# Hybrid transformer layer: recurrent branch, mLSTM heads, gated feed-forward, prompt plus samples

A Trainium2 kernel in raw Bass, and a series of changes to it. Each change is traced through the code, then its result is given.

The sync engine streams weight blocks of 128 output columns into two slots of `stage`, the scalar engine copies each block to `whi`, and the gpsimd engine forms the remainder in `wlo`. The tensor engine multiplies these blocks into two alternating PSUM slots of `ring`, which the scalar and vector engines empty. Recurrent gates, head scores and the sums of `xsq` use further PSUM banks beside `ring`. Running semaphore counts order the work: `w_loaded`, `w_hi` and `w_lo` for weights, `tile_done` and `tile_evicted` for PSUM slots, and one semaphore per further hand-over. Within one engine, `Chain` counts finished instructions, and `st.wait()` holds the engine until they have completed.

## The inputs

The reference program's inputs, by name, type and shape:

~~~text
x_prompt: float32 [1, 512, 1024]
x_sample: float32 [8, 8, 1024]
state_lru_conv: float32 [1, 8, 3, 1024]
state_lru_h: float32 [1, 8, 1024]
state_mlstm_C: float32 [1, 8, 4, 256, 256]
state_mlstm_n: float32 [1, 8, 4, 256]
state_mlstm_m: float32 [1, 8, 4]
state_ffn_conv: float32 [1, 8, 2, 5632]
meta_tokens: float32 [16, 1024]
norm1_g: float32 [1, 1024]
w_in: float32 [1, 1024, 7176]
b_in: float32 [1, 7176]
lru_conv_w: float32 [1, 4, 1024]
lru_conv_b: float32 [1, 1024]
lru_w_r: float32 [1, 16, 64, 64]
lru_b_r: float32 [1, 1024]
lru_w_i: float32 [1, 16, 64, 64]
lru_b_i: float32 [1, 1024]
lru_lambda: float32 [1, 1024]
mlstm_head_g: float32 [1, 1024]
w_branch_a: float32 [1, 1024, 1024]
w_branch_b: float32 [1, 1024, 1024]
w_out: float32 [1, 1024, 1024]
norm2_g: float32 [1, 1024]
w_up: float32 [1, 1024, 5632]
ffn_conv_w: float32 [1, 3, 5632]
ffn_conv_b: float32 [1, 5632]
w_down: float32 [1, 2816, 1024]
final_g: float32 [1024]
~~~

## The kernel

This version passes the check below. Parts that the changes do not touch are left out, as marked.

~~~python
import numpy as np
import concourse.bass as bass
from concourse import mybir
from contextlib import ExitStack
F32 = mybir.dt.float32
F32R = mybir.dt.float32r
ALU = mybir.AluOpType
ACT = mybir.ActivationFunctionType
ds = bass.ds
D = 1024
P = 128
KT = D // P
SEQ, META = 512, 16
TP = SEQ + META
NB, LS = 8, 8
T = TP + NB * LS
HALF = T // 2
TT = -(-T // P)
LAST = T - (TT - 1) * P
TAIL = LAST - NB * LS
NS = NB + 1
HEADS, DH = 4, 256
LW, FW = 4, 3
FF = 2816
UPT = 2 * FF // P
HK = FF // P // 2
BW = 64
EPS = 1e-6
LRU_C = 8.0
LSE_TERMS = 8
NEG = -1.0e30
COL_I = D + 4 * D
COL_F = COL_I + HEADS
COL_GA = COL_F + HEADS
COL_GB = COL_GA + D
C_N1, C_N2, C_BIN, C_BGA, C_BGB, C_CW, C_CB, C_BR, C_BI = 0, 8, 16, 56, 64, 72, 104, 112, 120
C_LAM, C_HG, C_H0 = 128, 136, 144
C_NS, C_FCB = 256, 320
C_FCW = (384, 384 + UPT, 512)
C_LC = (640, 768)
C_FC = 896
NROW = 15
ROWS = [128, 80, 108, 88, 44, 96, 96] + [88] * 8
B_GATE, B_U, B_GA, B_WA, B_HEAD = 0, 1, 9, 17, 25
B_GB = B_HEAD + 8 * HEADS
B_WB = B_GB + 8
B_OUT = B_WB + 8
B_FFN = B_OUT + 8
B_HALF = 2 * HK + 8
B_END = B_FFN + 2 * B_HALF
T_COLS = 0
T_XN = 4
T_GATE = T_XN + 8
T_U = T_GATE + 1
T_GA = T_U + 8
T_LC = T_GA + 8
T_WA = T_LC + 2
T_HEAD0 = T_WA + 8
T_HEAD = T_HEAD0 + 8
HT = 14
T_NOUT = T_HEAD + HT * HEADS
T_WB = T_NOUT + 1
T_OUT = T_WB + 16
T_FFN = T_OUT + 8
T_FC = T_FFN + 2 * B_HALF
T_FIN = T_FC + 6
TB = 4 * T
SLOT = 4 * HK * P
class Chain:
    def __init__(self, eng, sem):
        self.eng, self.sem, self.base, self.n = eng, sem, 0, 0
    def __call__(self, ins):
        ins.then_inc(self.sem, 1)
        self.n += 1
        return ins
    def wait(self):
        self.eng.wait_ge(self.sem, self.base + self.n)
    def link(self, ins):
        self(ins)
        self.wait()
    def loop(self, first, last, per, body):
        start = self.n
        with self.eng.Fori(first, last) as i:
            self.base = start + per * (i - first)
            self.n = 0
            body(i)
            assert self.n == per, (self.n, per)
        self.base, self.n = 0, start + per * (last - first)
def flat(ap):
    return ap.rearrange("p o t -> p (o t)")
def hybrid_layer(nc, a, o):
    w_in, b_in = a["w_in"][0], a["b_in"][0]
    ctx = ExitStack()
    with ctx:
        base = 16512
        def sb(name, shape, off, dt=F32):
            return nc.alloc_sbuf_tensor_at(name, shape, dt, offset=base + off)
        def sem(name):
            return ctx.enter_context(nc.semaphore(name))
# ... lines 100 to 122 left out
        UW = LW - 1 + T
# ... lines 124 to 128 left out
        SB = 6 * TB + 10240
        def head_slot(name, shape, off):
            return [sb(f"{name}{s}", shape, o_h + SB * s + off) for s in range(2)]
# ... lines 132 to 163 left out
        FP = FW - 1 + T
# ... lines 165 to 191 left out
        ring = ctx.enter_context(nc.psum_tensor("ring", [P, 2, 2, 512], F32))
        bank = ctx.enter_context(nc.psum_tensor("bank", [P, 4, 512], F32))
# ... lines 194 to 197 left out
        def rt(s, rows_=slice(0, P)):
            return ring[rows_, s, :, 0:HALF]
        def h2(ap):
            return ap.rearrange("p (h t) -> p h t", h=2)
        def h2o(ap):
            return ap.rearrange("p o (h t) -> p (o h) t", h=2)
# ... lines 204 to 208 left out
        const_done, gate_zero, sq_done, x_scaled, xn_hi = (
            sem("const_done"), sem("gate_zero"), sem("sq_done"), sem("x_scaled"), sem("xn_hi"))
        rms_done = sem("rms_done")
        gate_raw, gate_abs, gate_exp, gates_ready = (
            sem("gate_raw"), sem("gate_abs"), sem("gate_exp"), sem("gates_ready"))
        bd_in = [sem("bd_in0"), sem("bd_in1")]
        bd_zero, conv_done, lru_ps, lru_act, lru_q, lru_sq, lru_h, lru_hi, lru_lo = (
            sem("bd_zero"), sem("conv_done"), sem("lru_ps"), sem("lru_act"), sem("lru_q"),
            sem("lru_sq"), sem("lru_h"), sem("lru_hi"), sem("lru_lo"))
        c_in = [sem(f"c_in{n}") for n in range(4)]
        c_out = [sem(f"c_out{n}") for n in range(4)]
        cp_out = sem("cp_out")
        arg_part = sem("arg_part")
        scores, arg_done, w_done, p_done = sem("scores"), sem("arg_done"), sem("w_done"), sem("p_done")
        qe_done, kw_done, y_done, y_evicted, z_done, z_evicted = (
            sem("qe_done"), sem("kw_done"), sem("y_done"), sem("y_evicted"), sem("z_done"),
            sem("z_evicted"))
        hn_done, hsq_done, hrms_done, head_done = (
            sem("hn_done"), sem("hsq_done"), sem("hrms_done"), sem("head_done"))
        hb_hi, hb_lo, m_done, m_hi, m_lo = (
            sem("hb_hi"), sem("hb_lo"), sem("m_done"), sem("m_hi"), sem("m_lo"))
        xsq_done, ssum_part, x2_hi, x2_lo, frms, rbc_done = (
            sem("xsq_done"), sem("ssum_part"), sem("x2_hi"), sem("x2_lo"),
            sem("frms"), sem("rbc_done"))
        gate_conv, gelu_done, prod_done, g_hi, g_lo = (
# ... lines 234 to 239 left out
        def half_lo(h):
            return HK * h
        block = ctx.enter_context(nc.Block())
        @block.sync
        def _(sp):
            def kview(w, kt_):
                return w.rearrange("(k p) m -> p k m", p=P)
            def load(b, slot, src, c0, k0=0, kn=KT):
                sp.dma_start(stage[:, slot, 0:kn * P].rearrange("p (k m) -> p k m", m=P),
                             src.rearrange("(k p) m -> p k m", p=P)[:, k0:k0 + kn, c0]
                             ).then_inc(w_loaded[slot], 16)
            def stream(b0, src, c0):
                def pair(i):
                    for j in range(2):
                        b = b0 + 2 * i + j
                        sp.wait_ge(w_lo, b - 1)
                        load(b, (b0 + j) % 2, src, ds(c0 + 256 * i + 128 * j, P))
                with sp.Fori(0, 4) as i:
                    pair(i)
            xp, xs, meta = a["x_prompt"][0], a["x_sample"].rearrange("b l d -> (b l) d"), a["meta_tokens"]
            def load_x(dst, sems):
                sp.dma_start(dst[0:META, 0], meta).then_inc(sems[0], 16)
                sp.dma_start(dst[META:P, 0], xp[0:P - META]).then_inc(sems[0], 16)
                sp.dma_start(dst[:, 1:TT - 1], xp[P - META:P - META + 3 * P].rearrange("(i p) d -> p i d", p=P)
                             ).then_inc(sems[1], 16)
                sp.dma_start(dst[0:TAIL, TT - 1], xp[SEQ - TAIL:SEQ]).then_inc(sems[2], 16)
                sp.dma_start(dst[TAIL:LAST, TT - 1], xs).then_inc(sems[2], 16)
# ... lines 267 to 270 left out
                sp.dma_start(g0[:, :, at:at + HEADS],
                             w_in.rearrange("(k p) m -> p k m", p=P)[:, :, c0:c0 + HEADS]
                             ).then_inc(w_loaded[0], 16)
            load(1, 1, w_in, slice(0, P))
            sp.wait_ge(w_lo, 1)
            load(2, 0, w_in, slice(P, 2 * P))
            with sp.Fori(1, 4) as i:
                for j in range(2):
                    b = B_U + 2 * i + j
                    sp.wait_ge(w_lo, b - 1)
                    load(b, (B_U + j) % 2, w_in, ds(256 * i + 128 * j, P))
            sp.wait_ge(bd_zero, 1)
            with sp.Fori(0, 4) as i:
                for j in range(2):
                    b = B_GA + 2 * i + j
                    sp.wait_ge(w_lo, b - 1)
                    load(b, (B_GA + j) % 2, w_in, ds(COL_GA + 256 * i + 128 * j, P))
                    sp.wait_ge(lru_ps, 2 * i)
                    for g, w in enumerate((a["lru_w_r"][0], a["lru_w_i"][0])):
                        for hf in range(2):
                            sp.dma_start(bd[BW * hf:BW * hf + BW, j, g, BW * hf:BW * hf + BW],
                                         w[ds(4 * i + 2 * j + hf, 1)].rearrange("o c d -> (o c) d")
                                         ).then_inc(bd_in[j], 16)
            stream(B_WA, a["w_branch_a"][0], 0)
            sp.wait_ge(tile_evicted, T_LC + 2)
            sp.dma_start(o["p_lru_conv"][0, 0], conv_out[0:3, :]).then_inc(lru_out, 16)
            sp.dma_start(o["s_lru_conv"][0].rearrange("b j c -> (b j) c"), conv_out[3:27, :]).then_inc(lru_out, 16)
            sp.dma_start(o["p_lru_h"].rearrange("l b (f c) -> (l b f) c", c=P), h_out[0:8, :]).then_inc(lru_out, 16)
            sp.dma_start(o["s_lru_h"].rearrange("l b (f c) -> (l b f) c", c=P), h_out[8:72, :]).then_inc(lru_out, 16)
            def head_load(n):
                b = B_HEAD + n
                if n < 8 * HEADS:
                    h, part, j = n // 8, n % 8 // 2, n % 2
                    c0 = D * (1 + part) + DH * h + P * j
                else:
                    c0 = COL_GB + P * (n - 8 * HEADS)
                sp.wait_ge(w_lo, b - 1)
                load(b, b % 2, w_in, slice(c0, c0 + P))
            def c_load(n):
                if n >= 4:
                    sp.wait_ge(c_out[n % 4], 16 * (n // 4))
                sp.dma_start(cs[:, n % 4], a["state_mlstm_C"][0, n % NB, n // NB].rearrange("(i p) v -> p i v", p=P)
                             ).then_inc(c_in[n % 4], 16)
            def c_store(n):
                sp.wait_ge(z_evicted, 13 * (n // NB) + 5 + n % NB + 1)
                sp.dma_start(o["s_mlstm_C"][0, n % NB, n // NB].rearrange("(i p) v -> p i v", p=P), cs[:, n % 4]
                             ).then_inc(c_out[n % 4], 16)
# ... lines 318 to 321 left out
            with nc.allow_non_contiguous_dma(reason="32 single values"):
                sp.dma_start(o["s_mlstm_m"][0].rearrange("b h -> h b"), mout[:, 1:NS]).then_inc(m_out, 16)
            sp.wait_ge(tile_done, T_WA + 8)
            for n in range(4):
                c_load(n)
# ... lines 327 to 376 left out
            for n in range(6):
                sp.wait_ge(tile_evicted, T_FC + n + 1)
                w_ = min(D, 2 * FF - D * n)
                sp.dma_start(o["p_ffn_conv"][0, 0, :, D * n:D * n + w_], fout[0:2, n % 2, 0:w_]).then_inc(f_out[n % 2], 16)
                sp.dma_start(o["s_ffn_conv"][0].rearrange("b j c -> (b j) c")[:, D * n:D * n + w_],
                             fout[2:18, n % 2, 0:w_]).then_inc(f_out[n % 2], 16)
            yp, ys = o["y_prompt"][0], o["y_sample"].rearrange("b l d -> (b l) d")
            for i in range(TT):
# ... lines 385 to 388 left out
                elif i < TT - 1:
                    sp.dma_start(yp[P * i - META:P * i - META + P], y[:, i % 2]).then_inc(s, 16)
                else:
                    sp.dma_start(yp[SEQ - TAIL:SEQ], y[0:TAIL, i % 2]).then_inc(s, 16)
                    sp.dma_start(ys, y[TAIL:LAST, i % 2]).then_inc(s, 16)
            for s, n in ((lru_out, 4), (m_out, 2), (cp_out, 4), (n_out, 2), (f_out[0], 6), (f_out[1], 6),
                         (y_out[0], 4), (y_out[1], 2)):
                sp.wait_ge(s, 16 * n)
        @block.gpsimd
        def _(pool):
            st = Chain(pool, pool_step)
            pool.memset(stage[:, 0, 0:D], 0.0).then_inc(gate_zero, 1)
            st.link(pool.memset(ident[:, :], 0.0))
            st.link(pool.memset(sel[:, :, :], 0.0))
            st.link(pool.memset(mask[:, :, :], 0.0))
            st.link(pool.memset(misc[:, :], 1.0))
            st.wait()
            st.link(pool.memset(eps, EPS))
            pool.memset(ones[:, :], 1.0).then_inc(const_done, 1)
            pool.wait_ge(const_done, 1)
            st.link(pool.affine_select(out=ident[:, :], in_=ident[:, :], compare_op=ALU.not_equal, fill=1.0, base=0,
                                  pattern=[[-1, P]], channel_multiplier=1))
            for g in range(4):
                rr = slice(32 * g, 32 * g + HEADS)
                st.link(pool.affine_select(out=sel[rr, :, :], in_=sel[rr, :, :], compare_op=ALU.not_equal, fill=1.0,
                                      base=0, pattern=[[-1, HEADS], [0, P]], channel_multiplier=1))
            st.link(pool.affine_select(out=mask[:, :, :], in_=mask[:, :, :], compare_op=ALU.is_ge, fill=NEG, base=0,
                                  pattern=[[0, 2], [1, P]], channel_multiplier=-1))
            st.wait()
            for b in range(NB):
                c0 = TAIL + LS * b
                m = mask[:, 1, c0:c0 + LS]
                st.link(pool.affine_select(out=m, in_=m, compare_op=ALU.is_ge, fill=NEG, base=-c0,
                                      pattern=[[0, LS]], channel_multiplier=1))
            st.wait()
            pool.memset(bd[:, :, :, :], 0.0).then_inc(bd_zero, 1)
            pool.wait_ge(bd_zero, 1)
            st.wait()
            pool.memset(misc[:, 200:201], 0.0).then_inc(const_done, 1)
            def lo(b, slot, n):
                pool.wait_ge(w_hi, b + 1)
                pool.tensor_tensor(wlo[:, slot, 0:n], stage[:, slot, 0:n], whi[:, slot, 0:n].bitcast(F32),
                                   ALU.subtract).then_inc(w_lo, 1)
            def los(b0, n, size):
                with pool.Fori(0, n // 2) as i:
                    for j in range(2):
                        lo(b0 + 2 * i + j, (b0 + j) % 2, size)
            lo(0, 0, D)
            los(1, B_FFN - 1, D)
            for h in range(2):
                b0 = B_FFN + B_HALF * h
                los(b0, 2 * HK, D)
                los(b0 + 2 * HK, 8, HK * P)
        @block.scalar
        def _(act):
            st = Chain(act, act_step)
            def aview(ap):
                return ap.rearrange("(r c) -> r c", c=P)
            for rtile, r0, src in (
# ... lines 448 to 461 left out
                act.dma_start(rows[r0:r0 + src.shape[0], rtile], src).then_inc(rows_in, 16)
            act.wait_ge(const_done, 2)
            act.dma_start(gbias[:, 0:1], b_in[COL_I:COL_F].rearrange("(h o) -> h o", o=1)).then_inc(gate_rows_in, 16)
            act.dma_start(gbias[:, 1:2], b_in[COL_F:COL_GA].rearrange("(h o) -> h o", o=1)).then_inc(gate_rows_in, 16)
            with nc.allow_non_contiguous_dma(reason="32 single values"):
                act.dma_start(mst, a["state_mlstm_m"][0].rearrange("b h -> h b")).then_inc(gate_rows_in, 16)
            def hi(b, slot, n, t, loaded):
                act.wait_ge(w_loaded[slot], loaded)
                if t is not None:
                    act.wait_ge(tile_done, t)
                act.activation(whi[:, slot, 0:n], stage[:, slot, 0:n], ACT.Copy).then_inc(w_hi, 1)
            def loads_of(b):
                return 16 * (b // 2 + 1) + 16 * (1 - b % 2)
            def past():
                act.wait_ge(const_done, 1)
            def evict(t, out, in_, func, **kw_):
                act.wait_ge(tile_evicted, t)
                act.wait_ge(tile_done, t + 1)
                if not isinstance(t, int):
                    past()
                act.activation(out, in_, func, **kw_).then_inc(tile_evicted, 1)
            act.wait_ge(const_done, 1)
            for i in range(TT):
                n = P if i < TT - 1 else LAST
                if i != 2 and i != 3:
                    act.wait_ge(x_in[min(i, 1) if i < 4 else 2], 32 if i in (0, 4) else 16)
                if i:
                    st.wait()
                st(act.activation(sq_tok[0:n, :], x_tok[0:n, i], ACT.Square, accum_out=ss[0:n, i:i + 1]))
                st.wait()
                act.activation(rms[0:n, i:i + 1], ss[0:n, i:i + 1], ACT.Sqrt, scale=1.0 / D,
                               bias=eps[0:n]).then_inc(rms_done, 1)
            for g in range(4):
                act.wait_ge(tile_done, T_COLS + g + 1)
                ms = range(4 * g, min(4 * g + 4, NROW))
                for m in ms:
                    ins = act.activation(cols[:, P * m:P * m + ROWS[m]],
                                         wide[g % 2][:, P * (m % 4):P * (m % 4) + ROWS[m]], ACT.Copy)
                    if m < ms[-1]:
                        st(ins)
                    else:
                        ins.then_inc(tile_evicted, 1)
            hi(0, 0, D, None, 32)
            for f in range(8):
                t = T_XN + f
                act.wait_ge(tile_done, t + 1)
                act.activation(xh[:, f], wide[t % 2][:, 0:T], ACT.Copy, scale=cols[:, C_N1 + f:C_N1 + f + 1]
                               ).then_inc(xn_hi, 1)
            hi(1, 1, D, None, 16)
            t = T_GATE
            act.wait_ge(gate_rows_in, 48)
            act.wait_ge(tile_done, t + 1)
            st(act.activation(h2(gs[:, 0, :]), rt(t % 2, slice(0, HEADS)), ACT.Identity, bias=gbias[:, 0:1]))
            act.wait_ge(tile_evicted, t)
            act.activation(h2(gs[:, 1, :]), rt(t % 2, slice(32, 32 + HEADS)), ACT.Copy).then_inc(tile_evicted, 1)
            act.wait_ge(gate_abs, 1)
            act.activation(gs[:, 2, :], gs[:, 2, :], ACT.Exp, scale=-1.0).then_inc(gate_exp, 1)
            act.wait_ge(gate_abs, 2)
            act.activation(lam[0], lam[0], ACT.Exp, scale=-1.0).then_inc(gate_exp, 1)
            def u_pair(i):
                for j in range(2):
                    b, t = B_U + 2 * i + j, T_U + 2 * i + j
                    s = (B_U + j + 1) % 2
                    hi(b + 1, s, D, t, 16 * i + loads_of(B_U + j + 1))
                    evict(t, h2o(u[:, ds(2 * i + j, 1), LW - 1:UW]), rt((T_U + j) % 2), ACT.Identity,
                          bias=cols[:, ds(2 * i + (C_BIN + j), 1)])
            with act.Fori(0, 4) as i:
                u_pair(i)
            def ga_pair(i):
                for j in range(2):
                    b, t = B_GA + 2 * i + j, T_GA + 2 * i + j
                    f = 2 * i + j
                    s = (B_GA + j + 1) % 2
                    hi(b + 1, s, D, t, 16 * i + loads_of(B_GA + j + 1))
                    evict(t, h2o(merged[:, ds(f, 1), :]), rt((T_GA + j) % 2), ACT.Sigmoid,
                          bias=cols[:, ds(f + C_BGA, 1)])
                    act.wait_ge(lru_ps, f + 1)
                    past()
                    st(act.activation(h2(ri[:, j, 0]), bank[:, 0:2, 0:HALF], ACT.Sigmoid,
                                      bias=cols[:, ds(f + C_BR, 1)]))
                    act.activation(h2(ri[:, j, 1]), bank[:, 2:4, 0:HALF], ACT.Sigmoid,
                                   bias=cols[:, ds(f + C_BI, 1)]).then_inc(lru_act, 1)
                    st.wait()
                    past()
                    st(act.activation(th[:, j], ri[:, j, 0], ACT.Tanh, scale=negc_at(f)))
                    act.activation(flat(u[:, ds(f, 1), 0:T]), ri[:, j, 0], ACT.Exp, scale=negc_at(f)
                                   ).then_inc(lru_act, 1)
                    act.wait_ge(lru_q, f + 1)
                    act.activation(th[:, j], th[:, j], ACT.Sqrt, scale=-1.0).then_inc(lru_sq, 1)
                    act.wait_ge(lru_h, f + 1)
                    past()
                    act.activation(flat(hh[:, ds(f, 1), :]), flat(uc[:, ds(f, 1), :]), ACT.Copy).then_inc(lru_hi, 1)
            def negc_at(f):
                return negc[:, ds(f, 1)]
# ... lines 556 to 582 left out
            for h in range(HEADS):
# ... lines 584 to 588 left out
                for m in range(3):
                    t = t0 + 2 + m
                    w2 = wide[t % 2].rearrange("p (c w d) -> p c w d", w=2, d=DH)
                    act.wait_ge(tile_done, t + 1)
                    if m < 2:
                        st(act.activation(kt[s][:, 2 * m:2 * m + 2], w2[:, :, 0], ACT.Copy))
                        act.wait_ge(tile_evicted, t)
                        act.activation(vt[s][:, 2 * m:2 * m + 2], w2[:, :, 1], ACT.Copy).then_inc(tile_evicted, 1)
                    else:
                        st(act.activation(kt[s][0:LAST, 4], w2[0:LAST, 0, 0], ACT.Copy))
                        act.wait_ge(tile_evicted, t)
                        act.activation(vt[s][0:LAST, 4], w2[0:LAST, 0, 1], ACT.Copy).then_inc(tile_evicted, 1)
                for c in range(TT):
                    n, L = 5 * h + c, P if c < 4 else LAST
# ... lines 603 to 617 left out
            for f in range(8):
                act.activation(xh[:, f], hb[:, f], ACT.Copy).then_inc(hb_hi, 1)
            def wb_pair(i):
                for j in range(2):
                    b, t, f = B_WB + 2 * i + j, T_WB + 4 * i + 2 * j, 2 * i + j
                    hi(b + 1, (B_WB + j + 1) % 2, D, t, 16 * i + loads_of(B_WB + j + 1))
                    act.wait_ge(m_done, f + 1)
                    past()
                    act.activation(flat(mh[:, ds(f, 1), :]), flat(merged[:, ds(f, 1), :]), ACT.Copy).then_inc(m_hi, 1)
                    evict(t + 1, flat(resid[:, ds(f, 1), :]), wide[(T_WB + 1) % 2][:, 0:T], ACT.Copy)
            with act.Fori(0, 4) as i:
                wb_pair(i)
            act.wait_ge(m_lo, 8)
            def out_pair(i):
                for j in range(2):
                    b, t, f = B_OUT + 2 * i + j, T_OUT + 2 * i + j, 2 * i + j
                    hi(b + 1, (B_OUT + j + 1) % 2, D, t, 16 * i + loads_of(B_OUT + j + 1))
                    act.wait_ge(ssum_part, 2 * i)
                    act.wait_ge(tile_evicted, t + 1)
                    past()
                    act.activation(flat(xh[:, ds(f, 1), :]), flat(resid[:, ds(f, 1), :]), ACT.Copy,
                                   scale=cols[:, ds(f + C_N2, 1)]).then_inc(x2_hi, 1)
                    act.activation(xsq[:, j], flat(resid[:, ds(f, 1), :]), ACT.Square).then_inc(xsq_done, 1)
            with act.Fori(0, 4) as i:
                out_pair(i)
            act.wait_ge(ssum_part, 8)
            act.activation(h2(rbc[:, :]), bank[:, 0:2, 0:HALF], ACT.Sqrt, scale=1.0 / D, bias=eps).then_inc(frms, 1)
            for h in range(2):
                b0, t0 = B_FFN + B_HALF * h, T_FFN + B_HALF * h
                def up_pair(i, last):
                    for j in range(2):
                        b, t = b0 + 2 * i + j, t0 + 2 * i + j
                        n = HK * P if last and j else D
                        hi(b + 1, (b0 + j + 1) % 2, n, t, 16 * i + loads_of(b0 + j + 1))
                    g = HK * h + i
# ... lines 653 to 656 left out
                    act.activation(flat(gh[:, ds(i, 1), :]) if not last else gh[:, i], cv[:, 0], ACT.Copy
                                   ).then_inc(g_hi, 1)
                if h:
                    act.wait_ge(tile_done, t0)
                with act.Fori(0, HK - 1) as i:
                    up_pair(i, False)
# ... lines 663 to 675 left out
            for i in range(TT):
                n, t = P if i < TT - 1 else LAST, T_FIN + i
                act.wait_ge(tile_done, t + 1)
                if i:
                    st.wait()
# ... lines 681 to 686 left out
        def _(dve):
            st = Chain(dve, dve_step)
            stt, ts, tt, cpy = dve.scalar_tensor_tensor, dve.tensor_scalar, dve.tensor_tensor, dve.tensor_copy
            def mul_add(out, in0, scalar, in1, op0=ALU.mult, op1=ALU.add):
                return stt(out=out, in0=in0, scalar=scalar, in1=in1, op0=op0, op1=op1)
# ... lines 692 to 718 left out
            L_ = cols[:, C_LAM:C_LAM + 8]
# ... lines 720 to 759 left out
            def first(ap):
                return ap[:, sam].rearrange("p (b l) -> p b l", l=LS)[:, :, 0]
# ... lines 762 to 766 left out
            M = s4
# ... lines 768 to 773 left out
            A = yy
# ... lines 775 to 827 left out
            for h in range(HEADS):
# ... lines 829 to 835 left out
                for c in range(TT):
                    n, L, c0 = 5 * h + c, P if c < 4 else LAST, P * c
                    X = bx[n % 2]
# ... lines 839 to 849 left out
                    def keys(m):
                        if kap + m >= 2:
                            dve.wait_ge(z_done, kap + m - 1)
                        col = L - 1 if c < 4 else TAIL - 1 + LS * m
                        ts(kw[0:L, (kap + m) % 2], kt[s][0:L, c], w[:, col:col + 1], None, ALU.mult
                           ).then_inc(kw_done, 1)
                    def update(m):
                        dve.wait_ge(z_done, kap + m + 1)
                        Z = bz if (m % 2 == 0) else bx[(n + 1) % 2]
                        if m == 0:
                            C = cpr[:, :, :].rearrange("p i v -> p (i v)")
                        else:
                            nb = NB * h + m - 1
                            C = cs[:, nb % 4].rearrange("p i v -> p (i v)")
# ... lines 864 to 916 left out
            def wb_pair(i):
                for j in range(2):
                    f, t = 2 * i + j, T_WB + 4 * i + 2 * j
                    g_, m_ = gbs[:, ds(f, 1), :], merged[:, ds(f, 1), :]
                    dve.wait_ge(tile_done, t + 1)
                    dve.wait_ge(tile_evicted, t)
                    tt(h2o(g_), rt(T_WB % 2), h2o(g_), ALU.mult).then_inc(tile_evicted, 1)
# ... lines 924 to 933 left out
            def out_pair(i):
                for j in range(2):
                    f, t = 2 * i + j, T_OUT + 2 * i + j
                    r_ = resid[:, ds(f, 1), :]
                    dve.wait_ge(tile_done, t + 1)
                    tt(h2o(r_), rt((T_OUT + j) % 2), h2o(r_), ALU.add).then_inc(tile_evicted, 1)
                    dve.wait_ge(x2_hi, f + 1)
                    mul_add(flat(xl[:, ds(f, 1), :]), flat(r_), cols[:, ds(f + C_N2, 1)],
                            flat(xh[:, ds(f, 1), :]).bitcast(F32), ALU.mult, ALU.subtract).then_inc(x2_lo, 1)
# ... lines 943 to 949 left out
            for h in range(2):
                t0 = T_FFN + B_HALF * h
                def up_pair(i):
                    g = HK * h + i
                    for j in range(2):
                        t = t0 + 2 * i + j
                        ft = i + (HK * h + UPT // 2 * j)
                        U = up[:, j]
                        dve.wait_ge(tile_done, t + 1)
                        tt(h2(U[:, FW - 1:FP]), rt((t0 + j) % 2), h2(rbc[:, :]), ALU.mult).then_inc(tile_evicted, 1)
                        hist = cols[:, C_FC:C_FC + P * NB].rearrange("p (b c) -> p b c", c=P)
                        fs = fsamp[:, j]
                        for m in range(2):
                            st(cpy(fs[:, :, m:m + 1], hist[:, :, ds(ft + UPT * m, 1)]))
                        dve.wait_ge(tile_evicted, t + 1)
                        usm = U[:, FW - 1 + TP:FP].rearrange("p (b l) -> p b l", l=LS)
                        st(cpy(fs[:, :, FW - 1:], usm))
                        fl = flat(flast[:, ds(ft, 1), :])
                        st(cpy(fl[:, 0:2], U[:, TP:TP + 2]))
                        st(cpy(fl[:, 2:18].rearrange("p (b l) -> p b l", l=2), usm[:, :, LS - 2:]))
                        w = [cols[:, ds(ft + C_FCW[m], 1)] for m in range(FW)]
                        bias = cols[:, ds(ft + C_FCB, 1)]
                        cP = cv[:, j, 0:TP]
                        cS = cv[:, j, TP:T].rearrange("p (b l) -> p b l", l=LS)
                        if j == 0:
                            dve.wait_ge(g_hi, g)
                        st(ts(cP, U[:, 0:TP], w[0], bias, ALU.mult, ALU.add))
                        st.wait()
                        st(ts(cS, fs[:, :, 0:LS], w[0], bias, ALU.mult, ALU.add))
                        for m in range(1, FW):
                            st(mul_add(cP, U[:, m:m + TP], w[m], cP))
                            st.wait()
                            ins = mul_add(cS, fs[:, :, m:m + LS], w[m], cS)
                            if m == FW - 1 and j:
                                ins.then_inc(gate_conv, 1)
                            else:
                                st(ins)
                    st.wait()
                    dve.wait_ge(gelu_done, g + 1)
                    tt(cv[:, 0], cv[:, 0], cv[:, 1], ALU.mult).then_inc(prod_done, 1)
                    dve.wait_ge(g_hi, g + 1)
                    tt(flat(gl[:, ds(i, 1), :]), cv[:, 0], flat(gh[:, ds(i, 1), :]).bitcast(F32), ALU.subtract
                       ).then_inc(g_lo, 1)
                if h:
                    dve.wait_ge(tile_done, t0)
                st.loop(0, HK, 2 * (5 + 2 + 4) - 1, up_pair)
                t1 = t0 + 2 * HK
                with dve.Fori(0, 4) as i:
                    for j in range(2):
                        t = t1 + 2 * i + j
                        r_ = resid[:, ds(2 * i + j, 1), :]
                        dve.wait_ge(tile_done, t + 1)
                        tt(h2o(r_), rt((t1 + j) % 2), h2o(r_), ALU.add).then_inc(tile_evicted, 1)
            dve.wait_ge(fg_in, 16)
# ... lines 1004 to 1012 left out
        def _(pe):
            def begin(t):
                if not isinstance(t, int) or t >= 2:
                    pe.wait_ge(tile_evicted, t - 1)
# ... lines 1017 to 1025 left out
            def gemm(b, t, bslot, tslot, kn, xh_, xl_, wait_k=None):
                pe.wait_ge(w_lo, b + 1)
                begin(t)
                split_product(lambda hf: ring[:, tslot, hf, 0:HALF], bslot, kn, xh_, xl_, wait_k).then_inc(tile_done, 1)
            pe.wait_ge(const_done, 2)
            pe.wait_ge(rows_in, 16 * 25)
            for g in range(4):
                t = T_COLS + g
                begin(t)
                for m in range(4 * g, min(4 * g + 4, NROW)):
                    last = pe.transpose(wide[t % 2][:, P * (m - 4 * g):P * (m - 4 * g) + ROWS[m]],
                                        rows[0:ROWS[m], m, :], ident[0:ROWS[m], 0:ROWS[m]])
                last.then_inc(tile_done, 1)
            pe.wait_ge(x_scaled, TT)
            def token_transposes(t, f, src):
                begin(t)
                for i in range(TT):
                    n = P if i < TT - 1 else LAST
                    last = pe.transpose(wide[t % 2][:, P * i:P * i + n], src[0:n, i, P * f:P * f + P], ident[0:n, 0:n])
                last.then_inc(tile_done, 1)
            for f in range(8):
                token_transposes(T_XN + f, f, x_tok)
            pe.wait_ge(tile_evicted, T_XN + 8)
            gemm(B_GATE, T_GATE, 0, T_GATE % 2, KT, xh, xl)
            with pe.Fori(0, 4) as i:
                for j in range(2):
                    gemm(B_U + 2 * i + j, T_U + 2 * i + j, (B_U + j) % 2, (T_U + j) % 2, KT, xh, xl)
            with pe.Fori(0, 4) as i:
                for j in range(2):
                    gemm(B_GA + 2 * i + j, T_GA + 2 * i + j, (B_GA + j) % 2, (T_GA + j) % 2, KT, xh, xl)
                    f = 2 * i + j
                    pe.wait_ge(conv_done, f + 1)
                    pe.wait_ge(bd_in[j], 64 * (i + 1))
                    pe.wait_ge(lru_act, 2 * f)
                    for g in range(2):
                        for hf in range(2):
                            last = pe.matmul(bank[:, 2 * g + hf, 0:HALF], bd[:, j, g, :],
                                             flat(uc[:, ds(f, 1), HALF * hf:HALF * hf + HALF]), start=True, stop=True)
                    last.then_inc(lru_ps, 1)
            pe.wait_ge(lru_lo, 8)
            t = T_LC
            begin(t)
            for f in range(8):
                last = pe.transpose(wide[t % 2][0:27, P * f:P * f + P], ulast[:, f, :], ident[:, :])
            last.then_inc(tile_done, 1)
            begin(t + 1)
            pe.transpose(wide[(t + 1) % 2][0:72, 0:P], stage[:, 0, D + 224:D + 224 + 72], ident[:, :]).then_inc(tile_done, 1)
            with pe.Fori(0, 4) as i:
                for j in range(2):
                    gemm(B_WA + 2 * i + j, T_WA + 2 * i + j, (B_WA + j) % 2, (T_WA + j) % 2, KT, hh, hl)
            for n in range(8):
                gemm(B_HEAD + n, T_HEAD0 + n, (B_HEAD + n) % 2, (T_HEAD0 + n) % 2, KT, xh, xl)
            def fill(h, n):
                b, t = B_HEAD + 8 * (h + 1) + n, T_HEAD + HT * h + 5 + n
                gemm(b, t, b % 2, t % 2, KT, xh, xl)
            pe.wait_ge(gates_ready, 1)
            for h in range(HEADS):
                s, t0 = h % 2, T_HEAD + HT * h
                for m, r0 in enumerate((64, 96)):
                    begin(t0 + m)
                    for hf in range(2):
                        last = pe.matmul(ring[:, (t0 + m) % 2, hf, 0:HALF], sel[r0:r0 + HEADS, h, :],
                                         gq[r0:r0 + HEADS, HALF * hf:HALF * hf + HALF], start=True, stop=True)
                    last.then_inc(tile_done, 1)
                for m in range(3):
                    t = t0 + 2 + m
                    begin(t)
                    for cc in range(2 if m < 2 else 1):
                        c = 2 * m + cc
                        L = P if c < 4 else LAST
                        for w_, src in enumerate((k[s], vf)):
                            for jj in range(2):
                                last = pe.transpose(wide[t % 2][0:L, 512 * cc + 256 * w_ + 128 * jj:][:, 0:P],
                                                    src[:, jj, P * c:P * c + L], ident[:, :])
                    last.then_inc(tile_done, 1)
                def score(c):
                    n, L, c0 = 5 * h + c, P if c < 4 else LAST, P * c
                    X = bx[n % 2]
                    if n >= 2:
                        pe.wait_ge(p_done, n - 1)
                    if h:
                        pe.wait_ge(z_evicted, 13 * h)
                    for jj in range(2):
                        pe.matmul(X[0:L, 0:L], k[s][:, jj, c0:c0 + L], q[s][:, jj, c0:c0 + L], start=jj == 0, stop=jj == 1)
                    pe.matmul(X[0:L, P:P + L], sel[0:HEADS, h, 0:L], gq[0:HEADS, c0:c0 + L], start=True, stop=False
                              ).then_inc(arg_part, 1)
                    pe.wait_ge(arg_part, n + 1)
                    pe.matmul(X[0:L, P:P + L], gq[32:32 + HEADS, c0:c0 + L], sel[32:32 + HEADS, h, 0:L],
                              start=False, stop=True).then_inc(scores, 1)
                def values(c):
                    n, L, c0 = 5 * h + c, P if c < 4 else LAST, P * c
                    kap = 13 * h + c
                    cpr = cp[s]
                    w = wt[0:L, n % 2]
                    pe.wait_ge(p_done, n + 1)
                    if n:
                        pe.wait_ge(y_evicted, n)
                    inter = c > 0
                    for jj in range(2):
                        pe.matmul(by[:, P * jj:P * jj + L], vt[s][0:L, c, P * jj:P * jj + P], pt[0:L, 0:L],
                                  start=jj == 0, stop=not inter, skip_group_check=True)
                    pe.matmul(by[:, 256:256 + L], ones[0:L, :], pt[0:L, 0:L], start=False, stop=not inter,
                              skip_group_check=True)
                    nu = 1 if c < 4 else NS
                    first_ = L - 1 if c < 4 else TAIL - 1
                    for jj in range(2):
                        last = pe.matmul(by[:, 384 + nu * jj:384 + nu * jj + nu], kt[s][0:L, c, P * jj:P * jj + P],
                                         w[:, first_:first_ + LS * (nu - 1) + 1:LS], start=False, stop=True,
                                         skip_group_check=True)
                    def across(cols_, C, ncol):
                        for jj in range(2):
                            for ii in range(2):
                                pe.matmul(by[:, P * jj + cols_.start:P * jj + cols_.stop], C[:, ii, P * jj:P * jj + P],
                                          qe[:, ii, c0 + cols_.start:c0 + cols_.stop], start=False, stop=ii == 1,
                                          skip_group_check=True)
                        for ii in range(2):
                            last = pe.matmul(by[:, 256 + cols_.start:256 + cols_.stop],
                                             ncol[:, ii:ii + 1].to_broadcast([P, P]),
                                             qe[:, ii, c0 + cols_.start:c0 + cols_.stop], start=False, stop=ii == 1,
                                             skip_group_check=True)
                        return last
                    def outer(m):
                        Z = bz if m % 2 == 0 else bx[(n + 1) % 2]
                        pe.wait_ge(kw_done, kap + m + 1)
                        if kap + m >= (2 if c == 4 else 1):
                            pe.wait_ge(z_evicted, kap + m - (1 if c == 4 and m > 1 else 0))
                        for ii in range(2):
                            lz = pe.matmul(Z[:, 256 * ii:256 * ii + 256], kw[0:L, (kap + m) % 2, P * ii:P * ii + P],
                                           vt[s][0:L, c, :], start=True, stop=True)
                        lz.then_inc(z_done, 1)
                    if inter:
                        pe.wait_ge(qe_done, 2 * h + 2)
                        pe.wait_ge(z_evicted, kap)
                        last = across(slice(0, L if c < 4 else TAIL), cpr, nst[:, 0, 2 * h:2 * h + 2])
                    if c < 4:
                        last.then_inc(y_done, 1)
                        outer(0)
                        return
                    outer(0)
                    for b in range(NB):
                        nb = NB * h + b
                        if b == 4:
                            fill(h, 5)
                        pe.wait_ge(c_in[nb % 4], 16 * (nb // 4 + 1))
                        last = across(slice(TAIL + LS * b, TAIL + LS * b + LS), cs[:, nb % 4],
                                      nst[:, 1 + b, 2 * h:2 * h + 2])
                        if b == NB - 1:
                            last.then_inc(y_done, 1)
                        outer(1 + b)
# ... lines 1175 to 1186 left out
                for hf in range(2):
                    for jj in range(2):
                        last = pe.matmul(ring[:, t % 2, hf, 0:HALF], ones[:, :], hsq[:, jj, HALF * hf:HALF * hf + HALF],
                                         start=jj == 0, stop=jj == 1)
                last.then_inc(tile_done, 1)
            t = T_NOUT
            pe.wait_ge(y_evicted, 5 * HEADS)
            begin(t)
            pe.transpose(wide[t % 2][0:72, 0:P], nst[:, :, :].rearrange("p b n -> p (b n)"), ident[:, :]
                         ).then_inc(tile_done, 1)
            pe.wait_ge(hb_lo, 8)
            for f in range(8):
# ... lines 1199 to 1204 left out
            def sum_squares(f):
                pe.wait_ge(xsq_done, f + 1)
                for hf in range(2):
                    last = pe.matmul(bank[:, hf, 0:HALF], ones[:, :], xsq[:, f % 2, HALF * hf:HALF * hf + HALF],
                                     start=f == 0, stop=f == 7)
                last.then_inc(ssum_part, 1)
# ... lines 1211 to 1222 left out
                def arrived(kk):
                    pe.wait_ge(g_lo, HK * h + kk + 1)
# ... lines 1225 to 1239 left out
_INS = ["x_prompt", "x_sample", "state_lru_conv", "state_lru_h", "state_mlstm_C", "state_mlstm_n",
# ... lines 1241 to 1243 left out
_OUTS = [("y_prompt", (1, SEQ, D)), ("y_sample", (NB, LS, D)),
# ... lines 1245 to 1248 left out
def kernel(**inputs):
# ... lines 1250 to 1253 left out
    for name in _INS:
        x = np.ascontiguousarray(inputs[name])
        arrays[f"in_{name}"] = x
        a[name] = nc.dram_tensor(f"in_{name}", x.shape, mybir.dt.from_np(x.dtype), kind="ExternalInput").ap()
    for name, shape in _OUTS:
        o[name] = nc.dram_tensor(f"out_{name}", shape, F32, kind="ExternalOutput").ap()
# ... lines 1260 to 1263 left out
~~~

## The check

Each version is built for the chip and then run in the instruction-level simulator with its race detector on. The run must end, and the outputs must be finite and agree with the reference within bounds. A version can fail by a data race (a PSUM bank conflict among them), a semaphore race, a deadlock, NaN or inf, wrong values, a read of memory that it has not written, or a refusal by the build. The simulator fills memory that was never written with NaN and refuses most reads of bytes that still belong to an earlier tile.

## Change 1, to the kernel above

~~~diff
--- before.py
+++ after.py
@@ -218,7 +218,6 @@
         c_in = [sem(f"c_in{n}") for n in range(4)]
         c_out = [sem(f"c_out{n}") for n in range(4)]
         cp_out = sem("cp_out")
-        arg_part = sem("arg_part")
         scores, arg_done, w_done, p_done = sem("scores"), sem("arg_done"), sem("w_done"), sem("p_done")
         qe_done, kw_done, y_done, y_evicted, z_done, z_evicted = (
             sem("qe_done"), sem("kw_done"), sem("y_done"), sem("y_evicted"), sem("z_done"),
@@ -492,15 +491,8 @@
                 act.activation(rms[0:n, i:i + 1], ss[0:n, i:i + 1], ACT.Sqrt, scale=1.0 / D,
                                bias=eps[0:n]).then_inc(rms_done, 1)
             for g in range(4):
-                act.wait_ge(tile_done, T_COLS + g + 1)
-                ms = range(4 * g, min(4 * g + 4, NROW))
-                for m in ms:
-                    ins = act.activation(cols[:, P * m:P * m + ROWS[m]],
-                                         wide[g % 2][:, P * (m % 4):P * (m % 4) + ROWS[m]], ACT.Copy)
-                    if m < ms[-1]:
-                        st(ins)
-                    else:
-                        ins.then_inc(tile_evicted, 1)
+                w_ = min(4, NROW - 4 * g) * P
+                evict(T_COLS + g, cols[:, 512 * g:512 * g + w_], wide[g % 2][:, 0:w_], ACT.Copy)
             hi(0, 0, D, None, 32)
             for f in range(8):
                 t = T_XN + f
@@ -632,11 +624,12 @@
                 for j in range(2):
                     b, t, f = B_OUT + 2 * i + j, T_OUT + 2 * i + j, 2 * i + j
                     hi(b + 1, (B_OUT + j + 1) % 2, D, t, 16 * i + loads_of(B_OUT + j + 1))
-                    act.wait_ge(ssum_part, 2 * i)
                     act.wait_ge(tile_evicted, t + 1)
                     past()
                     act.activation(flat(xh[:, ds(f, 1), :]), flat(resid[:, ds(f, 1), :]), ACT.Copy,
                                    scale=cols[:, ds(f + C_N2, 1)]).then_inc(x2_hi, 1)
+                    act.wait_ge(ssum_part, 2 * i)
+                    past()
                     act.activation(xsq[:, j], flat(resid[:, ds(f, 1), :]), ACT.Square).then_inc(xsq_done, 1)
             with act.Fori(0, 4) as i:
                 out_pair(i)
@@ -1107,9 +1100,7 @@
                         pe.wait_ge(z_evicted, 13 * h)
                     for jj in range(2):
                         pe.matmul(X[0:L, 0:L], k[s][:, jj, c0:c0 + L], q[s][:, jj, c0:c0 + L], start=jj == 0, stop=jj == 1)
-                    pe.matmul(X[0:L, P:P + L], sel[0:HEADS, h, 0:L], gq[0:HEADS, c0:c0 + L], start=True, stop=False
-                              ).then_inc(arg_part, 1)
-                    pe.wait_ge(arg_part, n + 1)
+                    pe.matmul(X[0:L, P:P + L], sel[0:HEADS, h, 0:L], gq[0:HEADS, c0:c0 + L], start=True, stop=False)
                     pe.matmul(X[0:L, P:P + L], gq[32:32 + HEADS, c0:c0 + L], sel[32:32 + HEADS, h, 0:L],
                               start=False, stop=True).then_inc(scores, 1)
                 def values(c):
~~~

The change removes `arg_part` between the two matmuls in `score`, merges each group's copies into `cols` into one `evict` call, and moves the `ssum_part` wait down to the `xsq` write. Two things are to be checked: whether the two matmuls into `X[0:L, P:P + L]` stay ordered in their bank, and whether every element of `wide[g % 2][:, 0:w_]` has been written when read.

The first matmul into `X[0:L, P:P + L]` reads partitions 0-3 of `sel` and `gq`, the second partitions 32-35, so they sit in different row tiles. The Trainium skill's PSUM page says matmuls complete in program order, but that writes from different row tiles of one tiling mode into one bank and quadrant collide, with an error from four fp32 columns up. Each writes 128 or 80 columns and no wait now separates them, which is a fault on a chip.

That code runs in the head loop; the `cols` groups come earlier. The `wide` tiles lie in the two slots of `ring`. For `g` = 0, `w_` is 4 * 128 = 512, and one activation reads `wide[g % 2][:, 0:w_]` whole. The four `pe.transpose` calls write `ROWS[m]` = 128, 80, 108 and 88 columns at offsets 0, 128, 256 and 384.

Columns 208-255, 364-383 and 472-511 stay unwritten, and this is the first tile in its slot. `tile_done` orders the read after the transposes but fills no gap, so the eviction reads unwritten `ring` columns. On a chip that read alone would only copy stale bytes.

Verdict: it reads memory that it has not written, or goes out of bounds.

Result: the version read memory that it had not written, or went out of bounds.

~~~text
RuntimeError: Attempt to read data for psum tensor ring (id: 1) accessed memory that's partially uninitialized
~~~

## Change 2, to the kernel above

~~~diff
--- before.py
+++ after.py
@@ -398,15 +398,14 @@
         def _(pool):
             st = Chain(pool, pool_step)
             pool.memset(stage[:, 0, 0:D], 0.0).then_inc(gate_zero, 1)
-            st.link(pool.memset(ident[:, :], 0.0))
-            st.link(pool.memset(sel[:, :, :], 0.0))
-            st.link(pool.memset(mask[:, :, :], 0.0))
-            st.link(pool.memset(misc[:, :], 1.0))
+            st(pool.memset(ident[:, :], 0.0))
+            st(pool.memset(sel[:, :, :], 0.0))
+            st(pool.memset(mask[:, :, :], 0.0))
+            st(pool.memset(misc[:, :], 1.0))
             st.wait()
-            st.link(pool.memset(eps, EPS))
+            st(pool.memset(eps, EPS))
             pool.memset(ones[:, :], 1.0).then_inc(const_done, 1)
-            pool.wait_ge(const_done, 1)
-            st.link(pool.affine_select(out=ident[:, :], in_=ident[:, :], compare_op=ALU.not_equal, fill=1.0, base=0,
+            st(pool.affine_select(out=ident[:, :], in_=ident[:, :], compare_op=ALU.not_equal, fill=1.0, base=0,
                                   pattern=[[-1, P]], channel_multiplier=1))
             for g in range(4):
                 rr = slice(32 * g, 32 * g + HEADS)
~~~

The change turns the `st.link` calls on the opening gpsimd memsets and the `ident` `affine_select` into plain `st` calls, and drops the gpsimd wait on `const_done`. Two things are to be checked: whether the memset of `ident` has completed before `affine_select` reads it, and whether the first increment of `const_done` implies that `eps` has been written.

The memsets of `ident`, `sel`, `mask` and `misc` each add 1 to the chain's semaphore through `st(...)`. The `st.wait()` after them waits for all 4, and the `affine_select` on `ident` is issued behind it, so the zeros it reads have landed. That `affine_select` reads neither `eps` nor `ones`. The first `affine_select` on `sel` is still a `st.link`: it waits for 4 + 1 + 1 + 1 = 7, which covers the `eps` memset, the `ident` step and itself before the next partition group is touched. The tensor engine takes `ident` and `sel` only after `const_done` reaches 2, added behind a later `st.wait()`.

The first increment of `const_done` hangs on the memset of `ones`, issued right after that of `eps`. The Trainium skill's GPSIMD page says that each core starts its next instruction when its share of the previous one is finished, and that an instruction completes when all eight cores have drained their writes. When `ones` completes, every core has therefore written `eps`. The scalar engine's `act.wait_ge(const_done, 1)` thus covers `bias=eps[0:n]`. Its earlier `act.wait_ge(const_done, 2)` covers it too, since the second increment follows an `st.wait()` that counts the `eps` memset.

Verdict: it passes the check.

Result: the version passed the check.

## Change 3, to the kernel above

~~~diff
--- before.py
+++ after.py
@@ -280,17 +280,21 @@
                     sp.wait_ge(w_lo, b - 1)
                     load(b, (B_U + j) % 2, w_in, ds(256 * i + 128 * j, P))
             sp.wait_ge(bd_zero, 1)
-            with sp.Fori(0, 4) as i:
+            def ga_load(i):
                 for j in range(2):
                     b = B_GA + 2 * i + j
                     sp.wait_ge(w_lo, b - 1)
                     load(b, (B_GA + j) % 2, w_in, ds(COL_GA + 256 * i + 128 * j, P))
-                    sp.wait_ge(lru_ps, 2 * i)
+                    if not isinstance(i, int):
+                        sp.wait_ge(lru_ps, 2 * i)
                     for g, w in enumerate((a["lru_w_r"][0], a["lru_w_i"][0])):
                         for hf in range(2):
                             sp.dma_start(bd[BW * hf:BW * hf + BW, j, g, BW * hf:BW * hf + BW],
                                          w[ds(4 * i + 2 * j + hf, 1)].rearrange("o c d -> (o c) d")
                                          ).then_inc(bd_in[j], 16)
+            ga_load(0)
+            with sp.Fori(1, 4) as i:
+                ga_load(i)
             stream(B_WA, a["w_branch_a"][0], 0)
             sp.wait_ge(tile_evicted, T_LC + 2)
             sp.dma_start(o["p_lru_conv"][0, 0], conv_out[0:3, :]).then_inc(lru_out, 16)
@@ -971,8 +975,6 @@
                         bias = cols[:, ds(ft + C_FCB, 1)]
                         cP = cv[:, j, 0:TP]
                         cS = cv[:, j, TP:T].rearrange("p (b l) -> p b l", l=LS)
-                        if j == 0:
-                            dve.wait_ge(g_hi, g)
                         st(ts(cP, U[:, 0:TP], w[0], bias, ALU.mult, ALU.add))
                         st.wait()
                         st(ts(cS, fs[:, :, 0:LS], w[0], bias, ALU.mult, ALU.add))
@@ -1050,18 +1052,22 @@
             with pe.Fori(0, 4) as i:
                 for j in range(2):
                     gemm(B_U + 2 * i + j, T_U + 2 * i + j, (B_U + j) % 2, (T_U + j) % 2, KT, xh, xl)
-            with pe.Fori(0, 4) as i:
+            def ga_pair(i):
                 for j in range(2):
                     gemm(B_GA + 2 * i + j, T_GA + 2 * i + j, (B_GA + j) % 2, (T_GA + j) % 2, KT, xh, xl)
                     f = 2 * i + j
                     pe.wait_ge(conv_done, f + 1)
                     pe.wait_ge(bd_in[j], 64 * (i + 1))
-                    pe.wait_ge(lru_act, 2 * f)
+                    if not isinstance(f, int) or f:
+                        pe.wait_ge(lru_act, 2 * f)
                     for g in range(2):
                         for hf in range(2):
                             last = pe.matmul(bank[:, 2 * g + hf, 0:HALF], bd[:, j, g, :],
                                              flat(uc[:, ds(f, 1), HALF * hf:HALF * hf + HALF]), start=True, stop=True)
                     last.then_inc(lru_ps, 1)
+            ga_pair(0)
+            with pe.Fori(1, 4) as i:
+                ga_pair(i)
             pe.wait_ge(lru_lo, 8)
             t = T_LC
             begin(t)
~~~

The change peels the first iteration off the sync and tensor `B_GA` loops, leaving out their zero-valued waits, and removes the vector engine's `g_hi` wait before it writes `cv[:, 0]`. Two things are to be checked: whether the peeled and looped iterations together keep every needed wait on `bd` and `bank`, and whether `cv[:, 0]` is rewritten only after its copy into `gh` has finished.

`ga_load(0)` and `sp.Fori(1, 4)` together run `i` = 0 to 3. The wait left out at `i` = 0 was `lru_ps` at least 0, always true. From `i` = 1 on, `lru_ps` must reach `2 * i`, one increment per feature from its last matmul, so features 0 to 2i-1 have read `bd` before it is rewritten. Each pass adds four DMAs of 16 to `bd_in[j]`, which gives the `64 * (i + 1)` awaited. In `ga_pair(0)` only `f` = 0 loses its zero wait; `f` = 1 keeps `lru_act` at 2 and the loop keeps `2 * f`. The scalar engine adds 2 per feature: one when its second read of `bank` completes, and one on the Exp, which follows an `st.wait()` that covers the first read.

The scalar engine adds 1 to `g_hi` when its copy of `cv[:, 0]` into `gh` completes. Each vector pass ends with `dve.wait_ge(g_hi, g + 1)` before it forms `gl`. The removed wait in the next pass asked for that same count. With `HK` = 11, the last pass of `h` = 0 waits for 11, which is `g` for the first pass of `h` = 1; the very first pass needs 0. Every rewrite therefore follows the copy of the pass before.

Verdict: it passes the check.

Result: the version passed the check.
